# A change to a kernel

A Trainium2 kernel in raw Bass. Each change is traced through the code before it is run; then its result is given, and at the end why.

## The inputs

From the reference program:

~~~python
D_MODEL = 1024
BATCH = 1
SEQ = 512
DEPTH = 2
HEAD_DIM = 64
ROPE_THETA = 10000.0
NORM_EPS = 1e-6
D_FF = 4 * D_MODEL
Q_BLOCK = 128
A_HEADS = D_MODEL // (2 * HEAD_DIM)
IDX_HEADS = 4
DSA_TOPK = 256
B_HEADS = D_MODEL // (2 * HEAD_DIM)
B_KV_GROUPS = 2
CMP_BLOCK = 32
CMP_STRIDE = 16
CMP_HIDDEN = 256
SLC_BLOCK = 64
SLC_TOPN = 16
WINDOW = 512
C_HEADS = D_MODEL // (2 * HEAD_DIM)
EVEN_SPLITS = (A_HEADS * HEAD_DIM, HEAD_DIM, HEAD_DIM, IDX_HEADS * HEAD_DIM, HEAD_DIM, IDX_HEADS, B_HEADS * HEAD_DIM, 6 * B_KV_GROUPS * HEAD_DIM, 3 * B_HEADS)
EVEN_IN = sum(EVEN_SPLITS)
EVEN_MIX = (A_HEADS + B_HEADS) * HEAD_DIM
ODD_MIX = C_HEADS * 2 * HEAD_DIM
ODD_IN = 3 * ODD_MIX
DEPTH_2 = 1
GRID_W = 64
N_META = 16
EPS = 1e-6
NA_HEADS = 8
NA_HEAD_DIM = 64
NA_WIDTH = NA_HEADS * NA_HEAD_DIM
NA_WIN_H = 8
NA_WIN_W = 16
HG_HEADS = 4
HG_DK = 128
HG_DV = 128
HG_KDIM = HG_HEADS * HG_DK
HG_VDIM = HG_HEADS * HG_DV
HG_CHUNK = 16
D_FF_2 = 4 * D_MODEL
IN_COLS = sum(IN_SPLIT)
def setup_inputs(seed=0):
    out = dict(first_inputs(seed))
    for name, value in second_inputs(seed + 1).items():
        if name != "x":
            out[name + "_2"] = value
    return out
def setup_inputs(seed=0):
    import zlib
    import numpy as np
    out = dict(_drawn_inputs(seed))
    spreads = {}
    factors = {'even_cmp_pe': 7.324,
     'odd_lambda': 8.0,
     'hg_norm_2': 3.653,
     'na_rpb_2': 8.0,
     'hg_lb_logits_2': 5.391}
    for name, (base, spread) in spreads.items():
        noise = np.random.default_rng([zlib.crc32(name.encode()), seed]).standard_normal(out[name].shape)
        drawn = base * np.exp(spread * noise) if base else spread * noise
        out[name] = jnp.asarray(drawn.astype(out[name].dtype))
    for name, factor in factors.items():
        out[name] = (out[name] * factor).astype(out[name].dtype)
    return out
~~~

## The kernel

This version passes the check below. Parts that the changes do not touch are left out, as marked.

~~~python
import math
from contextlib import ExitStack
import numpy as np
import concourse.bass as bass
from concourse import mybir
F32 = mybir.dt.float32
BF16 = mybir.dt.bfloat16
U8 = mybir.dt.uint8
R32 = mybir.dt.float32r
ALU = mybir.AluOpType
ACT = mybir.ActivationFunctionType
AX = mybir.AxisListType
T = 512
D = 1024
NT = 4
KT = 8
META = 16
# ... lines 18 to 65 left out
class Signal:
# ... lines 67 to 69 left out
    def next(self, *names):
        self.n += self.by
        for name in names:
            assert Signal.counting or self.n <= self.values[name], name
            if Signal.counting:
                self.values[name] = self.n
        return self.sem, self.by
    def at(self, name):
        return self.sem, 1 if Signal.counting else self.values[name]
    def now(self, back=0):
        return self.sem, max(self.n - back * self.by, 1)
# ... lines 81 to 86 left out
def run(*programs):
    for p in programs:
        for _ in p:
            pass
def beside(main, other, n):
    for _ in main:
        for _ in range(n):
            next(other, None)
        yield
    for _ in other:
        yield
def build(nc, ins, out):
    ctx = ExitStack()
    with ctx:
        def sb(name, shape, dt=F32):
            return ctx.enter_context(nc.sbuf_tensor(name, shape, dt))[tuple(slice(None) for _ in shape)]
# ... lines 103 to 107 left out
        banks = ctx.enter_context(nc.psum_tensor("banks", [128, 8, 512], F32))[:, :, :]
        bank = [banks[:, i, :] for i in range(8)]
        h = sb("h", [128, NT, D])
        rows = sb("rows", [NROWS, 128])
        ident = sb("k_c_ident", [128, 128])
# ... lines 113 to 121 left out
        WH = [sb(f"wh{i}", [128, 2048], R32) for i in range(2)]
        WL = [sb(f"wl{i}", [128, 2048], R32) for i in range(2)]
        ARENA = 17920
        arena_at = nc.sbuf_base
        big = sb("big", [128, ARENA])
        hTr = nc.alloc_sbuf_tensor_at("hTr", [128, 16384], R32, offset=arena_at)[:, :]
        cols = sb("cols", [128, 128])
# ... lines 129 to 136 stand in the diff
        cosT = sb("k_c_cos", [128, T])
        sinT = sb("k_c_sin", [128, T])
        rotm = sb("k_c_rot", [128, 128])
# ... lines 140 to 143 left out
        winm = sb("k_c_win", [128, 64])
        lb = sb("lb", [128, 2, 2, 4])
        xs = [big[:, ARENA - (i + 1) * D:ARENA - i * D] for i in range(NT)]
        def region(at, shape):
            n = int(np.prod(shape[1:]))
            assert at + n <= ARENA, (at, shape)
            v = big[0:shape[0], at:at + n]
            return v.rearrange("p (a b) -> p a b", b=shape[2]) if len(shape) == 3 else v
        def regions(at, *shapes):
            views = []
            for shape in shapes:
                views.append(region(at, shape))
                at += int(np.prod(shape[1:]))
            return views, at
# ... lines 158 to 165 left out
        win_in, zero_in, pad_in = signal("win_in", 16), signal("zero_in", 16), signal("pad_in", 16)
        bias_in = [signal(f"bias_in{i}", 16) for i in range(2)]
        hgain_in, stored = signal("hgain_in", 16), signal("stored", 16)
        p_mm, p_turn, p_rot = signal("p_mm"), signal("p_turn"), signal("p_rot")
        p_score, p_flip, p_out, p_cmp, p_hg = [signal(n) for n in ("p_score", "p_flip", "p_out", "p_cmp", "p_hg")]
        a_hi, a_sq, a_part, a_keep, a_rope = [signal(n) for n in ("a_hi", "a_sq", "a_part", "a_keep", "a_rope")]
        a_up, a_exp, a_flip, a_misc, a_hg = [signal(n) for n in ("a_up", "a_exp", "a_flip", "a_misc", "a_hg")]
        v_lo, v_add, v_part, v_keep, v_rope = [signal(n) for n in ("v_lo", "v_add", "v_part", "v_keep", "v_rope")]
        v_norm, v_up, v_max, v_prob, v_top = [signal(n) for n in ("v_norm", "v_up", "v_max", "v_prob", "v_top")]
        v_misc, v_hg = signal("v_misc"), signal("v_hg")
        g_pow, g_cos, g_up, g_misc, g_hg = [signal(n) for n in ("g_pow", "g_cos", "g_up", "g_misc", "g_hg")]
# ... lines 177 to 185 left out
        def tm_piece(key, name, k0, c0, raw=False):
# ... lines 187 to 191 left out
        for k0 in (0, 4):
# ... lines 193 to 206 left out
        for c in range(2):
            src = ins["even_w_out"][:, c * 512:(c + 1) * 512]
# ... lines 209 to 253 left out
        def take(pe, key):
            kts, ncols, _, raw = SPEC[key]
            if Signal.counting:
                ORDER.append(key)
                if not raw:
                    SPLITS.append(key)
            if raw:
                pe.wait_ge(*piece_in[ORDER.index(key) % 2].at(key))
                return stage_of(key).rearrange("p (k n) -> p k n", n=ncols)
            pe.wait_ge(*v_lo.at(key))
            return [x.rearrange("p (k n) -> p k n", n=ncols) for x in halves_of(key)]
        at_split = {}
        def split(e, key, ahead=1):
# ... lines 267 to 284 left out
        engine = {}
# ... lines 286 to 297 left out
        def products(pe, outp, pairs, start, stop):
            n = len(pairs)
            for k, (lh, ll, rh, rl) in enumerate(pairs):
                for m, (x, y) in enumerate(((lh, rh), (lh, rl), (ll, rh))):
                    t = pe.matmul(outp, x, y, start=(start and k == 0 and m == 0), stop=(stop and k == n - 1 and m == 2))
            return t
        def tokens(k, t0, n):
            if t0 == T:
                return uMh[:, k, 0:n], uMl[:, k, 0:n]
            return uTh[:, k, t0:t0 + n], uTl[:, k, t0:t0 + n]
        def fm(pe, outp, w, c0, tag, n0=0, n=T):
            wh, wl = w
            for k in range(KT):
                if tag is not None:
                    pe.wait_ge(*v_part.at((tag, k)))
                t = products(pe, outp, [(wh[:, k, c0:c0 + 128], wl[:, k, c0:c0 + 128], *tokens(k, n0, n))],
                             k == 0, k == KT - 1)
            return t
        def tm(pe, outp, w, t0, part, ncols, k0):
            wh, wl = w
            return products(pe, outp, [(*tokens(k0 + k, t0, part), wh[:, k, 0:ncols], wl[:, k, 0:ncols])
                                       for k in range(4)], k0 == 0, k0 == 4)
# ... lines 320 to 336 left out
        def act_norm(act, tag, gname, g0):
            act.wait_ge(*v_misc.at("cols"))
            for k in range(KT):
                act.wait_ge(*p_turn.at((tag, k)))
                act.activation(uTh[:, k, 0:T], bank[k], ACT.Copy, scale=col(gname, g0 + k)).then_inc(*a_part.next((tag, k)))
            yield
# ... lines 343 to 350 left out
        def dve_norm_twice(dve, tag, gname, g0):
# ... lines 352 to 374 left out
        def pool_norm(pool, tag, twice=False):
            for i in range(NT):
                pool.wait_ge(*v_norm.at((tag, "ms", i)))
                pool.tensor_tensor(nrm[:, i, 5:6], nrm[:, i, 4:5], half[:, 0:1], ALU.pow).then_inc(*g_pow.next((tag, i)))
                if twice:
                    pool.wait_ge(*v_norm.at((tag, "ms2", i)))
                    pool.tensor_tensor(nrm[:, i, 8:9], nrm[:, i, 7:8], half[:, 0:1], ALU.pow).then_inc(
                        *g_pow.next((tag, "2", i)))
            yield
        def pe_add(pe, tag, lhs, nk, ready, free, banks=range(8)):
# ... lines 385 to 400 left out
        def act_add(act, tag, nk, norm=None, gain=False, scratch=None):
# ... lines 402 to 415 left out
        def dve_add(dve, tag, nk, norm=None, gain=False, banks=range(8)):
# ... lines 417 to 494 left out
                def free(pe, c, i):
                    if q < 3:
                        pe.wait_ge(*a_up.at((tag, "relu", q + 1, c * 4 + i)))
                    else:
                        pe.wait_ge(*v_add.at(((tag, "down", 2), c, i)))
# ... lines 500 to 517 left out
        def pool_mlp(pool, tag):
            for q in range(4):
                yield from pool_up(pool, tag, q)
# ... lines 521 to 603 left out
        (qaT, kaT, va, qiT, kiT, qbT, kcT, ksT, vsb, kwT, vcT, vw), at = regions(
            0, [128, 4, T], [128, T], [128, 4, 64], [128, 2, T], [128, T], [128, 4, T], [128, T], [128, T],
            [128, 4, 128], [128, T], [128, T], [128, 4, 128])
# ... lines 607 to 610 left out
        (X_0, X_1, cH, cG, w2s, kcc, vcc), _ = regions(X0, [128, 2, T], [128, 2, T], [128, 4, 62], [128, 4, 62],
                                                      [128, 4, 64], [128, 32], [128, 8, 64])
        X = (X_0, X_1)
# ... lines 614 to 1131 left out
            def free(pe, c, i):
                if c:
                    pe.wait_ge(*v_part.at(("dsa", 3)))
                elif i == 0:
                    pe.wait_ge(*v_rope.at("qa3"))
                else:
                    pe.wait_ge(*a_exp.at(("even", N_UNITS - 1 if i == 3 else N_UNITS - 2, 1)))
            return pe_add(pe, ("out0",), lhs, 8, ready, free, OUT0_BANKS)
        (QT, KTt, V, OQ, lm, lamb, lv, subg, PD0, PD1, PD2, TD0, TD1), _ = regions(
            0, [128, 8, T], [128, 8, T], [128, 4, D], [128, 2, T], [128, 128], [128, 256], [128, 4], [128, 1],
            [128, 528], [128, 528], [128, 528], [128, 528], [128, 528])
# ... lines 1143 to 1223 left out
            dve.tensor_tensor(uMl, meta_y, uMh.bitcast(F32), ALU.subtract).then_inc(*v_part.next("meta"))
# ... lines 1225 to 1308 left out
        def dve_dr(dve):
            for m in range(len(DR) + 1):
# ... lines 1311 to 1313 left out
                if m:
                    name, _, _, dest, _ = DR[m - 1]
# ... lines 1316 to 1350 left out
        def dve_diff_max(dve, n):
            hh, i = DIFF[n]
            for c in range(2):
                dve.wait_ge(*p_score.at(("diff", n, c)))
                dve.tensor_reduce(small[n % 16][:, c:c + 1], diff_bank(n, c)[:, 0:(i + 1) * 128], AX.X, ALU.max,
                                  negate=True).then_inc(*v_max.next(("diff", n, c)))
        def act_diff_exp(act, n):
            hh, i = DIFF[n]
            w, m = (i + 1) * 128, small[n % 16]
            for c in range(2):
# ... lines 1361 to 1366 left out
                act.activation(diff_p(n, c)[:, 0:w], diff_bank(n, c)[:, 0:w], ACT.Exp, bias=m[:, c:c + 1],
                               accum_out=m[:, 2 + c:3 + c]).then_inc(*a_exp.next(("diff", n, c)))
# ... lines 1369 to 1457 left out
        def pe_diff(pe):
            N = len(DIFF)
# ... lines 1460 to 1475 left out
        def act_diff(act):
            N = len(DIFF)
# ... lines 1478 to 1493 left out
        def dve_diff(dve):
            N = len(DIFF)
# ... lines 1496 to 1521 left out
        def pe_out1(pe):
# ... lines 1523 to 1526 left out
            def free(pe, c, i):
                if c:
                    pe.wait_ge(*v_part.at(("rows", 7)))
                elif i < 2:
                    pe.wait_ge(*v_rope.at("dq7"))
# ... lines 1532 to 1542 stand in the diff
            for f in range(4):
                if f % 2 == 0:
                    w = take(pe, ("nq", f // 2))
                t = fm(pe, bank[f % 4], w, f % 2 * 128, "n4" if f == 0 else None)
                t.then_inc(*p_mm.next(("nq", f), *([("free", ("nq", f // 2))] if f % 2 else [])))
                yield
        def dve_nq(dve):
            for f in range(4):
# ... lines 1551 to 1556 stand in the diff
            for f in range(4):
                if f % 2 == 0:
                    split("act", ("nq", f // 2))
                else:
                    act.wait_ge(*p_mm.at(("nq", f)))
                    act.activation(nq[:, f, :], bank[f][:, ::-1], ACT.Copy, scale=0.125).then_inc(*a_keep.next(("nq", f)))
                yield
        def kept(f, name):
            return (a_keep if f % 2 else v_keep).at((name, f))
        def pe_nk(pe):
            for f in range(4):
                if f % 2 == 0:
                    w = take(pe, ("nk", f // 2))
                pe.wait_ge(*kept(f, "nq"))
                fm(pe, bank[f], w, f % 2 * 128, None).then_inc(*p_mm.next(("nk", f)))
                t = fm(pe, bank[4 + f][:, 0:META], w, f % 2 * 128, None, T, META)
                t.then_inc(*p_mm.next(("nk", f, "meta"), *([("free", ("nk", f // 2))] if f % 2 else [])))
                yield
        def dve_nk(dve):
            for f in range(4):
                if f % 2 == 0:
# ... lines 1578 to 1584 stand in the diff
                if f % 2 == 0:
                    split("act", ("nk", f // 2))
# ... lines 1587 to 1635 stand in the diff
            pool.dma_start(pad.rearrange("h a b -> (h a) b"), ins["c_zero"]).then_inc(*zero_in.next("zero"))
            pool.wait_ge(*zero_in.at("zero"))
# ... lines 1638 to 1767 stand in the diff
            sets = []
            for d in range(2):
                views, at = regions(at, *[[128, T if c == 1 or (c == 0 and d) else T + META] for c in range(3)])
                sets.append(views)
            FQK.append(sets)
        assert at <= HG1
# ... lines 1774 to 1777 left out
        def dve_bounds(dve):
            dve.tensor_tensor(lb[:, :, 0, :], lg[:, :, 1, :], lg[:, :, 0, :], ALU.subtract)
            dve.tensor_tensor(lb[:, :, 1, :], lg[:, :, 0, :], lg[:, :, 1, :], ALU.subtract).then_inc(*v_hg.next("lb0"))
            dve.wait_ge(*a_hg.at("lb"))
            dve.tensor_scalar(lb, lb, 1.0, None, ALU.add).then_inc(*v_hg.next("lb1"))
            dve.wait_ge(*v_hg.now())
            dve.reciprocal(lb, lb).then_inc(*v_hg.next("lb"))
            yield
        def act_bounds(act):
# ... lines 1787 to 1854 stand in the diff
        def pe_z_free(pe, hd, x):
            n = 4 * hd + x - 2
            if n < 0:
                pe.wait_ge(*v_hg.at(("hq", 3)))
            elif n % 4 == 3:
                pe.wait_ge(*v_hg.at((n // 4, "diag")))
            else:
                pe.wait_ge(*a_hg.at((n // 4, "k", n % 4)))
        def pe_gates(pe, hd):
            wh, wl = take(pe, ("z", hd))
            for x, (d, c0, n) in enumerate(GATES):
                b = z_bank(hd, x)[:, 0:n]
                pe_z_free(pe, hd, x)
                for k in range(KT):
# ... lines 1869 to 1871 left out
                    if k == KT - 1:
                        t.then_inc(*p_mm.next(("z", hd, x), *([("free", ("z", hd))] if x == 2 else [])))
# ... lines 1874 to 1889 left out
        def act_gates(act, hd):
            split("act", ("z", hd))
            for x, (d, c0, n) in enumerate(GATES):
                F_, Q_, K_ = FQK[hd % 2][d]
# ... lines 1894 to 1913 left out
        def dve_gates(dve, hd):
            split("dve", ("z", hd))
            for x, (d, c0, n) in enumerate(GATES):
                F_, Q_, K_ = FQK[hd % 2][d]
# ... lines 1918 to 1936 left out
        def pool_gates(pool, hd):
            for x in range(3):
# ... lines 1939 to 1943 left out
                if x == 2:
                    F_, Q_, K_ = FQK[hd % 2][0]
# ... lines 1946 to 1958 left out
        def pe_levels(pe, hd):
            for li in range(7):
                for d in range(2):
                    F_, Q_, K_ = FQK[hd % 2][d]
# ... lines 1963 to 1993 left out
        def pool_levels(pool, hd):
            for li in range(7):
                for d in range(2):
# ... lines 1997 to 2002 left out
                    qv = pairs(Q_, T, m)[:, :, qs, :]
# ... lines 2004 to 2132 left out
            dve.tensor_tensor(oh, oh, r.unsqueeze(2).to_broadcast([128, 4, 128]), ALU.mult).then_inc(*v_hg.next((hd, "on")))
# ... lines 2134 to 2253 left out
        def pe_out2(pe):
            def ready(pe, g):
                pe.wait_ge(*v_part.at(("mix", g * 4 + 3)))
            def free(pe, c, i):
                pe.wait_ge(*v_part.at(("mix", 3)))
# ... lines 2259 to 2297 left out
        def pe_program(pe):
            pe.wait_ge(*rows_in.at("rows"))
            pe.wait_ge(*ident_in.at("ident"))
            pe.transpose(bank[7][:, 0:NROWS], rows[:, :], ident[0:NROWS, 0:NROWS]).then_inc(*p_turn.next("cols"))
# ... lines 2302 to 2309 left out
            for x in range(3):
                pe_er(pe, *divmod(2 + x, 3))
            run(pe_compressed(pe), pe_even(pe))
            run(pe_norm(pe, "n1"), pe_mlp(pe, "mlp0", "n1"))
# ... lines 2314 to 2320 stand in the diff
        def act_program(act):
            engine["act"], at_split["act"] = act, 0
            run(act_squares(act, "n0"))
            split("act", ORDER[0], 0)
            run(act_norm(act, "n0", "mix_norm_g", 0), act_rope(act, r_index))
# ... lines 2326 to 2331 left out
            act_er(act, 1)
            run(act_even(act), act_add(act, ("out0",), 8, "n1", False, (P[3], P[4])))
            run(act_norm(act, "n1", "mlp_norm_g", 0), act_mlp(act, "mlp0", "n2"))
# ... lines 2335 to 2342 stand in the diff
            run(act_norm(act, "n5", "norm_mlp_2", 0), act_mlp(act, "mlp2", "final"))
        def dve_program(dve):
            engine["dve"], at_split["dve"] = dve, 0
# ... lines 2346 to 2356 left out
            split("dve", ("w1", 1, 1))
            dve_gelu(dve)
            run(dve_compressed(dve), dve_even(dve), dve_add(dve, ("out0",), 8, "n1", False, OUT0_BANKS))
            run(dve_norm(dve, "n1", "mlp_norm_g", 0), dve_mlp(dve, "mlp0", "n2"))
            run(dve_norm(dve, "n2", "mix_norm_g", 8), dve_meta(dve), dve_values(dve), dve_lambda(dve))
# ... lines 2362 to 2369 stand in the diff
            run(dve_norm(dve, "n5", "norm_mlp_2", 0), dve_mlp(dve, "mlp2", "final"), dve_final(dve))
        def pool_program(pool):
            pool.dma_start(big[:, X0 + 1792:X0 + 1920], ins["c_causal"]).then_inc(*masks_in.next("masks"))
            pool.dma_start(big[:, X0 + 1920:X0 + 2048], ins["c_cmp"]).then_inc(*masks_in.next("masks"))
            pool.wait_ge(*v_misc.at("half"))
            run(pool_norm(pool, "n0"))
            pool.wait_ge(*masks_in.at("masks"))
            pool.wait_ge(*ident_in.at("ident"))
            pool.tensor_copy(causal, big[:, X0 + 1792:X0 + 1920])
            pool.tensor_copy(cmpm, big[:, X0 + 1920:X0 + 2048])
            pool.tensor_copy(identb, ident).then_inc(*g_misc.next("masks"))
            pool.wait_ge(*piece_in[1].at(ORDER[1]))
            pool.dma_start(big[:, X0:X0 + 1792], ins["c_lev"]).then_inc(*lev_in.next("lev"))
            pool.wait_ge(*lev_in.at("lev"))
            pool.tensor_copy(lev, big[:, X0:X0 + 1792]).then_inc(*g_misc.next("lev"))
# ... lines 2385 to 2390 left out
            run(pool_norm(pool, "n1"), pool_mlp(pool, "mlp0"), pool_norm(pool, "n2"), pool_lambda(pool))
            run(pool_meta(pool), pool_diff(pool))
# ... lines 2393 to 2400 stand in the diff
            pool.wait_ge(*p_turn.at(("n5", 7)))
            pool.dma_start(fgain, bass.AP(ins["norm_final_2"].tensor, 0, [[0, 128], [1, D]])).then_inc(*gain_in.next("final"))
            run(pool_mlp(pool, "mlp2"), pool_norm(pool, "final"))
# ... lines 2404 to 2428 left out
def kernel(**inputs):
# ... lines 2430 to 2435 left out
    for n, a in arrays.items():
        ins[n] = nc.dram_tensor(n, a.shape, mybir.dt.from_np(a.dtype), kind="ExternalInput").ap()
# ... lines 2438 to 2448 left out
~~~

## The check

Each version is built for the chip and then run in the instruction-level simulator with its race detector on. The run must end, and the outputs must be finite and agree with the reference within bounds. A version can fail by a data race, a semaphore race, a deadlock, NaN or inf, wrong values, a read of memory that it has not written, or a refusal by the build. The simulator fills memory that was never written with NaN and refuses most reads of bytes that still belong to an earlier tile.

## Change 1, to the kernel above

~~~diff
--- before.py
+++ after.py
@@ -129,8 +129,10 @@
         lev = sb("lev", [128, 14 * 128], U8)
         nrm = sb("nrm", [128, NT, 16])
         small = [sb(f"sm{i}", [128, 16]) for i in range(16)]
-        P = [sb(f"p{i}", [128, 528]) for i in range(5)]
-        TT = [sb(f"t{i}", [128, 528]) for i in range(4)]
+        PP = sb("p", [128, 5, 528])
+        TP = sb("t", [128, 4, 528])
+        P = [PP[:, i, :] for i in range(5)]
+        TT = [TP[:, i, :] for i in range(4)]
         q_at = nc.sbuf_base
         Q = [sb(f"q{i}", [128, D]) for i in range(2)]
         Qr = nc.alloc_sbuf_tensor_at("qr", [128, 2 * D], R32, offset=q_at)[:, :]
@@ -1532,11 +1534,12 @@
                 else:
                     pe.wait_ge(*a_exp.at(("diff", 31, 1)))
             return pe_add(pe, ("out1",), lhs, 8, ready, free, OUT1_BANKS)
-        (nq, nk, nv, nbr), at = regions(0, [128, 4, T], [128, 4, T + META], [128, 4, T], [128, 2, 896])
+        (nq, nk, nv, nbr), at = regions(0, [128, 4, T], [128, 4, T + 2 * META], [128, 4, T], [128, 2, 896])
         HG0 = 2048
         HG1 = max(at, HG0 + 7040)
         (hv, hsg, hq, nvm, hvm, ST, oh), _ = regions(
             HG1, [128, 4, T], [128, 4, T], [128, 4, T], [META, T], [META, T], [128, 8, 128], [128, 4, 128])
+        na_third = region(HG1 + 3 * 4 * T + 2 * T, [128, 2, T + META])
         onT, ohT = nq, hq
         pad = nc.dram_tensor("pad", (8, 15, 128), F32, kind="Internal").ap()
         def pe_nq(pe):
@@ -1551,6 +1554,9 @@
                 if f % 2 == 0:
                     split("dve", ("nq", f // 2))
                     dve.wait_ge(*p_mm.at(("nq", f)))
+                    if f == 0:
+                        dve.memset(nk[:, :, T:T + 2 * META], 0.0).then_inc(*v_keep.next("nk zero"))
+                        dve.wait_ge(*v_keep.now())
                     dve.tensor_scalar(nq[:, f, :], bank[f][:, ::-1], 0.125, None, ALU.mult).then_inc(*v_keep.next(("nq", f)))
                 yield
         def act_nq(act):
@@ -1578,7 +1584,10 @@
                     split("dve", ("nk", f // 2))
                     dve.wait_ge(*p_mm.at(("nk", f, "meta")))
                     dve.tensor_copy(nk[:, f, 0:T], bank[f])
-                    dve.tensor_copy(nk[:, f, T:T + META], bank[4 + f][:, 0:META]).then_inc(*v_keep.next(("nk", f)))
+                    for g in range(2):
+                        s = slice(g * 64, (g + 1) * 64)
+                        t = dve.tensor_copy(nk[s, f, T + g * META:T + (g + 1) * META], bank[4 + f][s, 0:META])
+                    t.then_inc(*v_keep.next(("nk", f)))
                 yield
         def act_nk(act):
             for f in range(4):
@@ -1587,49 +1596,42 @@
                 else:
                     act.wait_ge(*p_mm.at(("nk", f, "meta")))
                     act.activation(nk[:, f, 0:T], bank[f], ACT.Copy)
-                    act.activation(nk[:, f, T:T + META], bank[4 + f][:, 0:META], ACT.Copy).then_inc(*a_keep.next(("nk", f)))
-                yield
-        TOK_BANKS = {"nv": (0, 1, 2, 3, 4), "hv": (5, 6, 7, 0, 1), "hg": (2, 3, 4, 5)}
-        def pe_tok(pe, tag, free):
-            bks = TOK_BANKS[tag]
+                    act.wait_ge(*v_keep.at("nk zero"))
+                    for g in range(2):
+                        s = slice(g * 64, (g + 1) * 64)
+                        t = act.activation(nk[s, f, T + g * META:T + (g + 1) * META], bank[4 + f][s, 0:META], ACT.Copy)
+                    t.then_inc(*a_keep.next(("nk", f)))
+                yield
+        def pe_nv(pe):
             for k0 in (0, 4):
-                w = take(pe, (tag, k0))
-                for i, b in enumerate(bks):
+                w = take(pe, ("nv", k0))
+                for i in range(NT + 1):
+                    part = 128 if i < NT else META
                     if k0 == 0:
-                        free(pe, i)
-                    part = 128 if i < NT else META
-                    t = tm(pe, bank[b][0:part, :], w, i * 128, part, 512, k0)
-                    names = [(tag, i)] if k0 else []
-                    if i == len(bks) - 1:
-                        names.append(("free", (tag, k0)))
+                        pe.wait_ge(*kept(i % 4, "nk"))
+                    t = tm(pe, bank[i][0:part, :], w, i * 128, part, 512, k0)
+                    names = [("nv", i)] if k0 else []
+                    if i == NT:
+                        names.append(("free", ("nv", k0)))
                     if names:
                         t.then_inc(*p_mm.next(*names))
             yield
-        def pe_nv(pe):
-            def free(pe, i):
-                pe.wait_ge(*kept(i if i < 4 else 0, "nk"))
-            return pe_tok(pe, "nv", free)
-        def keep_bank(tag, i):
-            dest, meta = {"nv": (nv, nvm), "hv": (hv, hvm)}[tag]
-            b = bank[TOK_BANKS[tag][i]]
-            return (dest[:, i, :], b) if i < NT else (meta, b[0:META, :])
-        def act_tok(act, tag):
+        def act_nv(act):
             for k0 in (0, 4):
-                split("act", (tag, k0))
+                split("act", ("nv", k0))
             for i in (1, 3):
-                dest, b = keep_bank(tag, i)
-                act.wait_ge(*p_mm.at((tag, i)))
-                act.activation(dest, b, ACT.Copy).then_inc(*a_keep.next((tag, i)))
-            yield
-        def dve_tok(dve, tag):
+                act.wait_ge(*p_mm.at(("nv", i)))
+                act.activation(nv[:, i, :], bank[i], ACT.Copy).then_inc(*a_keep.next(("nv", i)))
+            yield
+        def dve_nv(dve):
             for k0 in (0, 4):
-                split("dve", (tag, k0))
+                split("dve", ("nv", k0))
             for i in (0, 2, 4):
-                dest, b = keep_bank(tag, i)
-                dve.wait_ge(*p_mm.at((tag, i)))
-                dve.tensor_copy(dest, b).then_inc(*v_keep.next((tag, i)))
-            yield
-        NB = [nbr[:, i, :] for i in range(2)]
+                dve.wait_ge(*p_mm.at(("nv", i)))
+                dve.tensor_copy(nv[:, i, :] if i < NT else nvm, bank[i] if i < NT else bank[i][0:META, :]).then_inc(
+                    *v_keep.next(("nv", i)))
+            yield
+        NB = [nbr[:, 0, :], nbr[:, 1, :], Q[1][:, 0:896], big[:, at:at + 896]]
         def pool_pad(pool):
             pool.wait_ge(*p_turn.at(("n4", 7)))
             pool.dma_start(winm, ins["c_win"]).then_inc(*win_in.next("win"))
@@ -1638,130 +1640,221 @@
             pool.dma_start(pad[:, :, 48:79], ins["na_rpb_2"].rearrange("o h a b -> (o h) a b")).then_inc(*pad_in.next("pad"))
             pool.wait_ge(*pad_in.at("pad"))
             yield
-        def pool_bias(pool):
-            for hh in range(8):
-                b = NB[hh % 2]
-                if hh >= 2:
-                    pool.wait_ge(*v_max.at(("na", (hh - 2) * 4 + 3, "s")))
-                for e2 in range(2):
-                    src = bass.AP(pad.tensor, hh * 15 * 128 + e2 * 128, [[1, 64], [128, 14], [1, 64]])
-                    pool.dma_start(b[e2 * 64:(e2 + 1) * 64, :].rearrange("p (a b) -> p a b", b=64), src).then_inc(
-                        *bias_in[hh % 2].next(("bias", hh)))
-                if hh == 0:
-                    pool.wait_ge(*win_in.at("win"))
-                pool.wait_ge(*bias_in[hh % 2].at(("bias", hh)))
-                bv = b.rearrange("p (a b) -> p a b", b=64)
-                pool.tensor_tensor(bv, bv, winm.unsqueeze(1).to_broadcast([128, 14, 64]), ALU.add).then_inc(
-                    *g_misc.next(("bias", hh)))
-                yield
-        NA = [(hh, i) for hh in range(8) for i in range(NT)]
-        def na_p(n):
-            return P[n % 5]
-        def na_rows(hh):
-            return slice((hh % 2) * 64, (hh % 2) * 64 + 64)
+        def pool_bias(pool, hh):
+            b = NB[hh % 4]
+            if hh >= 4:
+                pool.wait_ge(*v_max.at(("na", (hh // 2 - 2) * 4 + 3, "s")))
+            elif hh == 2:
+                pool.wait_ge(*v_norm.at(("n4", 3)))
+            for e2 in range(2):
+                src = bass.AP(pad.tensor, hh * 15 * 128 + e2 * 128, [[1, 64], [128, 14], [1, 64]])
+                pool.dma_start(b[e2 * 64:(e2 + 1) * 64, :].rearrange("p (a b) -> p a b", b=64), src).then_inc(
+                    *bias_in[hh % 2].next(("bias", hh)))
+            if hh == 0:
+                pool.wait_ge(*win_in.at("win"))
+            pool.wait_ge(*bias_in[hh % 2].at(("bias", hh)))
+            bv = b.rearrange("p (a b) -> p a b", b=64)
+            pool.tensor_tensor(bv, bv, winm.unsqueeze(1).to_broadcast([128, 14, 64]), ALU.add).then_inc(
+                *g_misc.next(("bias", hh)))
+        NA = [(f, i) for f in range(4) for i in range(NT)]
+        JOBS = [("hq", f) for f in range(4)] + [("hv", i) for i in range(NT + 1)] + [("hg", i) for i in range(NT)]
+        NA_STEPS = len(NA) + 3
+        JOBS_AT = [[] for _ in range(NA_STEPS)]
+        for x in range(2 * len(JOBS)):
+            JOBS_AT[x * (NA_STEPS - 1) // (2 * len(JOBS))].append(divmod(x, 2))
+        job_w = {}
+        def job_bank(jb):
+            kind, x = JOBS[jb]
+            return bank[6 + jb % 2][0:META, :] if x == NT else bank[6 + jb % 2]
+        def job_kept(jb):
+            return (a_keep if jb % 2 else v_keep).at(("job", jb))
+        def pe_job(pe, jb, hf):
+            kind, x = JOBS[jb]
+            if hf == 0:
+                pe.wait_ge(*(job_kept(jb - 2) if jb >= 2 else kept(2 + jb, "nk")))
+            names = [("job", jb)] if hf else []
+            if kind == "hq":
+                if hf == 0 and x % 2 == 0:
+                    job_w[kind] = take(pe, (kind, x // 2))
+                wh, wl = job_w[kind]
+                s = slice(x % 2 * 128, (x % 2 + 1) * 128)
+                t = products(pe, job_bank(jb), [(wh[:, k, s], wl[:, k, s], *tokens(k, 0, T))
+                                                for k in range(hf * 4, hf * 4 + 4)], hf == 0, hf == 1)
+                if hf and x % 2:
+                    names.append(("free", (kind, x // 2)))
+            else:
+                if x == 0:
+                    job_w[kind, hf] = take(pe, (kind, hf * 4))
+                t = tm(pe, job_bank(jb), job_w[kind, hf], x * 128, 128 if x < NT else META, 512, hf * 4)
+                if jb + 1 == len(JOBS) or JOBS[jb + 1][0] != kind:
+                    names.append(("free", (kind, hf * 4)))
+            if names:
+                t.then_inc(*p_mm.next(*names))
+        def job_dest(jb):
+            kind, x = JOBS[jb]
+            return hvm if x == NT else {"hq": hq, "hv": hv, "hg": hsg}[kind][:, x, :]
+        def act_job(act, jb):
+            if jb % 2:
+                act.wait_ge(*p_mm.at(("job", jb)))
+                act.activation(job_dest(jb), job_bank(jb), ACT.Copy).then_inc(*a_keep.next(("job", jb)))
+        def dve_job(dve, jb):
+            if jb % 2 == 0:
+                dve.wait_ge(*p_mm.at(("job", jb)))
+                dve.tensor_copy(job_dest(jb), job_bank(jb)).then_inc(*v_keep.next(("job", jb)))
+        def jobs_done(n):
+            return [jb for jb, hf in JOBS_AT[n - 1] if hf] if 0 < n <= NA_STEPS else []
+        def split_jobs(name, n):
+            for jb, hf in JOBS_AT[n] if n < NA_STEPS else ():
+                kind, x = JOBS[jb]
+                if hf == 0 and kind == "hq" and x % 2 == 0:
+                    split(name, (kind, x // 2))
+                elif hf == 0 and kind != "hq" and x == 0:
+                    split(name, (kind, 0))
+        NP = [PP[:, 0:2, :], PP[:, 2:4, :], na_third]
+        def na_pair(n):
+            return NP[n % 3]
+        def na_turned(n):
+            return TP[:, 2 * (n % 2):2 * (n % 2) + 2, 0:T]
+        def na_meta(n):
+            return P[4][0:META, (n % 2) * 256:(n % 2 + 1) * 256]
+        NA_META = bank[2][:, 0:2 * META]
+        NA_META_T = bank[2][0:META, 256:512]
         def pe_na_scores(pe, n):
-            hh, i = NA[n]
-            p, f = na_rows(hh), hh // 2
-            qv = nq[p, f, T - (i + 1) * 128:T - i * 128]
-            b0, b1 = bank[2 * n % 4], bank[(2 * n + 1) % 4]
+            f, i = NA[n]
             if n == 0:
-                for x in range(4):
+                for x in range(3):
                     pe.wait_ge(*kept(x, "nv"))
-                pe.wait_ge(*v_keep.at(("nv", 4)))
+            else:
+                pe.wait_ge(*v_max.at(("na", n - 1, "s")))
+            qv = [nq[g * 64:(g + 1) * 64, f, T - (i + 1) * 128:T - i * 128] for g in range(2)]
+            for g in range(2):
+                pe.matmul(bank[g], qv[g], nk[g * 64:(g + 1) * 64, f, 0:T], start=True, stop=True)
             if n >= 2:
-                pe.wait_ge(*v_max.at(("na", n - 2, "s")))
-            pe.matmul(b0, qv, nk[p, f, 0:T], start=True, stop=True)
-            pe.matmul(b1[:, 0:META], qv, nk[p, f, T:T + META], start=True, stop=True).then_inc(*p_score.next(("na", n)))
+                pe.wait_ge(*v_misc.at(("na", n - 2)))
+            pe.matmul(NA_META, nq[:, f, T - (i + 1) * 128:T - i * 128], nk[:, f, T:T + 2 * META],
+                      start=True, stop=True).then_inc(*p_score.next(("na", n)))
         def dve_na_max(dve, n):
-            hh, i = NA[n]
-            q, m = na_p(n), small[n % 16]
+            f, i = NA[n]
+            q, m = na_pair(n), small[n % 16]
             o = (6 - 2 * i) * 64
             dve.wait_ge(*p_score.at(("na", n)))
             if i == 0:
-                dve.wait_ge(*g_misc.at(("bias", hh)))
-            if n >= 5:
-                dve.wait_ge(*p_flip.at(("na", n - 5)))
-            dve.tensor_tensor(q[:, 0:T], bank[2 * n % 4], NB[hh % 2][:, o:o + T], ALU.add)
-            dve.tensor_copy(q[:, T:T + META], bank[(2 * n + 1) % 4][:, 0:META]).then_inc(*v_max.next(("na", n, "s")))
+                dve.wait_ge(*g_misc.at(("bias", 2 * f + 1)))
+            if n >= 3:
+                dve.wait_ge(*p_flip.at(("na", n - 3)))
+            for g in range(2):
+                dve.tensor_tensor(q[:, g, 0:T], bank[g], NB[(2 * f + g) % 4][:, o:o + T], ALU.add)
+            dve.tensor_copy(q[:, :, T:T + META], NA_META.rearrange("p (g n) -> p g n", g=2)).then_inc(
+                *v_max.next(("na", n, "s")))
             dve.wait_ge(*v_max.now())
-            dve.tensor_reduce(m[:, 0:1], q, AX.X, ALU.max, negate=True).then_inc(*v_max.next(("na", n)))
+            dve.tensor_reduce(m[:, 0:2], q, AX.X, ALU.max, negate=True).then_inc(*v_max.next(("na", n)))
         def act_na_exp(act, n):
-            q, m = na_p(n), small[n % 16]
+            q, m = na_pair(n), small[n % 16]
             act.wait_ge(*v_max.at(("na", n)))
-            act.activation(q, q, ACT.Exp, bias=m[:, 0:1], accum_out=m[:, 1:2]).then_inc(*a_exp.next(("na", n)))
+            for g in range(2):
+                act.activation(q[:, g, :], q[:, g, :], ACT.Exp, bias=m[:, g:g + 1], accum_out=m[:, 2 + g:3 + g]).then_inc(
+                    *a_exp.next(("na", n, g)))
         def dve_na_prob(dve, n):
-            q, m = na_p(n), small[n % 16]
-            dve.wait_ge(*a_exp.at(("na", n)))
-            dve.reciprocal(m[:, 2:3], m[:, 1:2]).then_inc(*v_prob.next(("na", n, "r")))
+            q, m = na_pair(n), small[n % 16]
+            dve.wait_ge(*a_exp.at(("na", n, 1)))
+            dve.reciprocal(m[:, 4:6], m[:, 2:4]).then_inc(*v_prob.next(("na", n, "r")))
             dve.wait_ge(*v_prob.now())
-            dve.tensor_scalar(q, q, m[:, 2:3], None, ALU.mult).then_inc(*v_prob.next(("na", n)))
+            for g in range(2):
+                t = dve.tensor_scalar(q[:, g, :], q[:, g, :], m[:, 4 + g:5 + g], None, ALU.mult)
+            t.then_inc(*v_prob.next(("na", n)))
         def pe_na_flip(pe, n):
-            q = na_p(n)
+            q = na_pair(n)
             pe.wait_ge(*v_prob.at(("na", n)))
-            if n >= 1:
+            if n:
                 pe.wait_ge(*a_flip.at(("na", n - 1)))
                 pe.wait_ge(*v_misc.at(("na", n - 1)))
-            for k in range(4):
-                pe.transpose(bank[4][:, k * 128:(k + 1) * 128], q[:, k * 128:(k + 1) * 128], ident)
-            pe.transpose(bank[5][0:META, 0:128], q[:, T:T + META], ident).then_inc(*p_flip.next(("na", n)))
+            else:
+                pe.wait_ge(*kept(3, "nv"))
+                pe.wait_ge(*v_keep.at(("nv", 4)))
+            for g in range(2):
+                for k in range(4):
+                    s = slice(k * 128, (k + 1) * 128)
+                    pe.transpose(bank[3 + g][:, s], q[:, g, s], ident)
+            if n + 1 < len(NA):
+                pe.wait_ge(*v_max.at(("na", n + 1, "s")))
+            for g in range(2):
+                t = pe.transpose(NA_META_T[:, g * 128:(g + 1) * 128], q[:, g, T:T + META], ident)
+            t.then_inc(*p_flip.next(("na", n)))
         def act_na_flip(act, n):
             act.wait_ge(*p_flip.at(("na", n)))
             if n >= 2:
                 act.wait_ge(*p_out.at(("na", n - 2)))
-            act.activation(TT[2 * n % 4][:, 0:T], bank[4], ACT.Copy).then_inc(*a_flip.next(("na", n)))
+            act.activation(na_turned(n), banks[:, 3:5, :], ACT.Copy).then_inc(*a_flip.next(("na", n)))
         def dve_na_flip(dve, n):
             dve.wait_ge(*p_flip.at(("na", n)))
             if n >= 2:
                 dve.wait_ge(*p_out.at(("na", n - 2)))
-            dve.tensor_copy(TT[(2 * n + 1) % 4][0:META, 0:128], bank[5][0:META, 0:128]).then_inc(*v_misc.next(("na", n)))
+            dve.tensor_copy(na_meta(n), NA_META_T).then_inc(*v_misc.next(("na", n)))
         def pe_na_out(pe, n):
-            hh, i = NA[n]
-            f = hh // 2
-            o = bank[6 + f % 2][na_rows(hh), T - (i + 1) * 128:T - i * 128]
+            f, i = NA[n]
             pe.wait_ge(*a_flip.at(("na", n)))
             pe.wait_ge(*v_misc.at(("na", n)))
-            if f >= 2 and n % 8 == 0:
-                pe.wait_ge(*a_keep.at(("on", f - 2)))
+            if i == 0:
+                pe.wait_ge(*(a_keep.at(("on", f - 1)) if f else kept(1, "nk")))
+            o = [bank[5][g * 64:(g + 1) * 64, T - (i + 1) * 128:T - i * 128] for g in range(2)]
             for k in range(4):
-                pe.matmul(o, nv[:, k, hh * 64:hh * 64 + 64], TT[2 * n % 4][:, k * 128:(k + 1) * 128],
-                          start=(k == 0), stop=False)
-            t = pe.matmul(o, nvm[:, hh * 64:hh * 64 + 64], TT[(2 * n + 1) % 4][0:META, 0:128], start=False, stop=True)
+                for g in range(2):
+                    hh = 2 * f + g
+                    pe.matmul(o[g], nv[:, k, hh * 64:hh * 64 + 64], na_turned(n)[:, g, k * 128:(k + 1) * 128],
+                              start=(k == 0), stop=False)
+            for g in range(2):
+                hh = 2 * f + g
+                t = pe.matmul(o[g], nvm[:, hh * 64:hh * 64 + 64], na_meta(n)[:, g * 128:(g + 1) * 128], start=False, stop=True)
             t.then_inc(*p_out.next(("na", n)))
         def act_na_out(act, n):
-            hh, i = NA[n]
-            if n % 8 == 7:
-                f = hh // 2
+            f, i = NA[n]
+            if i == 3:
                 act.wait_ge(*p_out.at(("na", n)))
-                act.activation(onT[:, f, :], bank[6 + f % 2][:, ::-1], ACT.Copy).then_inc(*a_keep.next(("on", f)))
+                act.activation(onT[:, f, :], bank[5][:, ::-1], ACT.Copy).then_inc(*a_keep.next(("on", f)))
         def pe_na(pe):
             N = len(NA)
-            for n in range(N + 6):
-                if n >= 6:
-                    pe_na_out(pe, n - 6)
-                if 0 <= n - 4 < N:
-                    pe_na_flip(pe, n - 4)
+            for n in range(NA_STEPS):
+                jobs = list(JOBS_AT[n])
+                if jobs:
+                    pe_job(pe, *jobs.pop(0))
+                if n >= 3:
+                    pe_na_out(pe, n - 3)
+                for jb, hf in jobs:
+                    pe_job(pe, jb, hf)
+                if 0 <= n - 2 < N:
+                    pe_na_flip(pe, n - 2)
                 if n < N:
                     pe_na_scores(pe, n)
                 yield
         def act_na(act):
             N = len(NA)
-            for n in range(N + 6):
-                if n >= 6:
-                    act_na_out(act, n - 6)
-                if 0 <= n - 4 < N:
-                    act_na_flip(act, n - 4)
+            for n in range(NA_STEPS + 1):
+                for jb in jobs_done(n):
+                    act_job(act, jb)
                 if 0 <= n - 1 < N:
                     act_na_exp(act, n - 1)
+                if 0 <= n - 3 < N:
+                    act_na_out(act, n - 3)
+                if 0 <= n - 2 < N:
+                    act_na_flip(act, n - 2)
+                if n == 0:
+                    split_jobs("act", 0)
+                split_jobs("act", n + 1)
                 yield
         def dve_na(dve):
             N = len(NA)
-            for n in range(N + 6):
-                if 0 <= n - 4 < N:
-                    dve_na_flip(dve, n - 4)
-                if 0 <= n - 3 < N:
-                    dve_na_prob(dve, n - 3)
+            for n in range(NA_STEPS + 1):
+                if 0 <= n - 2 < N:
+                    dve_na_prob(dve, n - 2)
                 if 0 <= n - 1 < N:
                     dve_na_max(dve, n - 1)
+                for jb in jobs_done(n):
+                    dve_job(dve, jb)
+                if 0 <= n - 2 < N:
+                    dve_na_flip(dve, n - 2)
+                if n == 0:
+                    split_jobs("dve", 0)
+                split_jobs("dve", n + 1)
                 yield
         FQK, at = [], HG0
         for s in range(2):
@@ -1787,68 +1880,39 @@
             act.wait_ge(*v_hg.at("lb0"))
             act.activation(lb, lb, ACT.Exp).then_inc(*a_hg.next("lb"))
             yield
-        def pe_hv(pe):
-            def free(pe, i):
-                if i == 0:
-                    pe.wait_ge(*a_keep.at(("on", 3)))
-            return pe_tok(pe, "hv", free)
-        def pe_hg(pe):
-            return pe_tok(pe, "hg", lambda pe, i: pe.wait_ge(*v_keep.at(("hv", 0))) if i == 3 else None)
         hgain = Q[0][:, 0:T]
         def pool_gain(pool):
             pool.wait_ge(*a_hg.at("lb"))
             pool.dma_start(hgain, bass.AP(ins["hg_norm_2"].tensor, 0, [[0, 128], [1, T]])).then_inc(*hgain_in.next("hgain"))
             yield
+        def act_silu(act):
+            for f in range(4):
+                act.wait_ge(*job_kept(f))
+                act.wait_ge(*p_flip.at(("na", 15)))
+                act.activation(P[f][:, 0:T], hq[:, f, :], ACT.Sigmoid).then_inc(*a_hg.next(("hq", f)))
+            yield
+        def dve_silu(dve):
+            for f in range(4):
+                dve.wait_ge(*a_hg.at(("hq", f)))
+                dve.tensor_tensor(hq[:, f, :], P[f][:, 0:T], hq[:, f, :], ALU.mult).then_inc(*v_hg.next(("hq", f)))
+            yield
         def act_gain(act):
-            for k0 in (0, 4):
-                split("act", ("hg", k0))
             for i in range(NT):
-                act.wait_ge(*p_mm.at(("hg", i)))
-                act.activation(P[i][:, 0:T], bank[TOK_BANKS["hg"][i]], ACT.Sigmoid).then_inc(*a_hg.next(("hg", i)))
+                act.wait_ge(*job_kept(9 + i))
+                act.wait_ge(*p_out.at(("na", 15)))
+                act.activation(TT[i][:, 0:T], hsg[:, i, :], ACT.Sigmoid).then_inc(*a_hg.next(("hg", i)))
             yield
         def dve_gain(dve):
-            for k0 in (0, 4):
-                split("dve", ("hg", k0))
             for i in range(NT):
                 dve.wait_ge(*a_hg.at(("hg", i)))
-                dve.tensor_tensor(P[i][:, 0:T], P[i][:, 0:T], bank[TOK_BANKS["hg"][i]], ALU.mult).then_inc(
-                    *v_hg.next(("silu", i)))
+                dve.tensor_tensor(hsg[:, i, :], TT[i][:, 0:T], hsg[:, i, :], ALU.mult).then_inc(*v_hg.next(("silu", i)))
             yield
         def pool_silu_gain(pool):
             pool.wait_ge(*hgain_in.at("hgain"))
             for i in range(NT):
                 pool.wait_ge(*v_hg.at(("silu", i)))
-                pool.tensor_tensor(hsg[:, i, :], P[i][:, 0:T], hgain, ALU.mult).then_inc(*g_hg.next(("hsg", i)))
-            yield
-        HQ_P = (4, 0, 1, 2)
-        def pe_hq(pe):
-            for f in range(4):
-                if f % 2 == 0:
-                    w = take(pe, ("hq", f // 2))
-                if f == 0:
-                    pe.wait_ge(*kept(3, "hv"))
-                    pe.wait_ge(*v_keep.at(("hv", 4)))
-                if f == 2:
-                    pe.wait_ge(*v_hg.at(("silu", 1)))
-                t = fm(pe, bank[f], w, f % 2 * 128, None)
-                t.then_inc(*p_mm.next(("hq", f), *([("free", ("hq", f // 2))] if f % 2 else [])))
-                yield
-        def act_hq(act):
-            for f in range(4):
-                if f % 2 == 0:
-                    split("act", ("hq", f // 2))
-                act.wait_ge(*p_mm.at(("hq", f)))
-                if f:
-                    act.wait_ge(*g_hg.at(("hsg", f - 1)))
-                act.activation(P[HQ_P[f]][:, 0:T], bank[f], ACT.Sigmoid).then_inc(*a_hg.next(("hq", f)))
-                yield
-        def dve_hq(dve):
-            for f in range(4):
-                if f % 2 == 0:
-                    split("dve", ("hq", f // 2))
-                dve.wait_ge(*a_hg.at(("hq", f)))
-                dve.tensor_tensor(hq[:, f, :], P[HQ_P[f]][:, 0:T], bank[f], ALU.mult).then_inc(*v_hg.next(("hq", f)))
-                yield
+                pool.tensor_tensor(hsg[:, i, :], hsg[:, i, :], hgain, ALU.mult).then_inc(*g_hg.next(("hsg", i)))
+            yield
         GATES = ((0, 0, T), (0, T, META), (1, 0, T))
         def z_bank(hd, x):
             return bank[(4 * hd + x) % 2]
@@ -2314,7 +2378,6 @@
             run(pe_norm(pe, "n2"), pe_values(pe), pe_meta_columns(pe), pe_diff(pe))
             run(pe_norm(pe, "n3"), pe_mlp(pe, "mlp1", "n3"))
             run(pe_norm(pe, "n4"), pe_nq(pe), pe_nk(pe), pe_nv(pe), pe_na(pe))
-            run(pe_hv(pe), pe_hg(pe), pe_hq(pe))
             run(heads_of(lambda hd: pe_gates(pe, hd), lambda hd: pe_levels(pe, hd), lambda hd: pe_rest(pe, hd)))
             run(beside(pe_mixing(pe, 0), pe_rest(pe, 3), 2), pe_mixing(pe, 1), pe_out2(pe))
             run(pe_norm(pe, "n5"), pe_mlp(pe, "mlp2", "n5"))
@@ -2335,8 +2398,8 @@
             run(act_norm(act, "n2", "mix_norm_g", 8), act_meta(act), act_values(act), act_lambda(act), act_meta_columns(act))
             run(act_diff(act), act_add(act, ("out1",), 8, "n3"))
             run(act_norm(act, "n3", "mlp_norm_g", 8), act_mlp(act, "mlp1", "n4", True))
-            run(act_norm(act, "n4", "norm_mix_2", 0), act_nq(act), act_nk(act), act_tok(act, "nv"), act_na(act))
-            run(act_bounds(act), act_tok(act, "hv"), act_gain(act), act_hq(act))
+            run(act_norm(act, "n4", "norm_mix_2", 0), act_nq(act), act_nk(act), act_nv(act), act_bounds(act), act_na(act))
+            run(act_silu(act), act_gain(act))
             run(heads_of(lambda hd: act_gates(act, hd), lambda hd: iter(range(14)), lambda hd: act_rest(act, hd)))
             run(beside(act_mixing(act, 0), act_rest(act, 3), 2), act_mixing(act, 1), act_mixed(act))
             run(act_add(act, ("out2",), 8, "n5"))
@@ -2362,8 +2425,8 @@
             run(dve_meta_columns(dve), dve_meta_rest(dve))
             run(dve_diff(dve), dve_add(dve, ("out1",), 8, "n3", False, OUT1_BANKS))
             run(dve_norm(dve, "n3", "mlp_norm_g", 8), dve_mlp(dve, "mlp1", "n4", True))
-            run(dve_norm_twice(dve, "n4", "norm_mix_2", 0), dve_nq(dve), dve_nk(dve), dve_tok(dve, "nv"), dve_na(dve))
-            run(dve_bounds(dve), dve_tok(dve, "hv"), dve_gain(dve), dve_hq(dve))
+            run(dve_norm_twice(dve, "n4", "norm_mix_2", 0), dve_nq(dve), dve_nk(dve), dve_nv(dve), dve_bounds(dve), dve_na(dve))
+            run(dve_silu(dve), dve_gain(dve))
             run(heads_of(lambda hd: dve_gates(dve, hd), lambda hd: dve_levels(dve, hd), lambda hd: dve_rest(dve, hd)))
             run(beside(dve_mixing(dve, 0), dve_rest(dve, 3), 2), dve_mixing(dve, 1), dve_mixed(dve))
             run(dve_add(dve, ("out2",), 8, "n5"))
@@ -2393,8 +2456,12 @@
             run(pool_norm(pool, "n3"))
             pool.wait_ge(*p_turn.at(("n3", 7)))
             pool.dma_start(fgain, bass.AP(ins["final_norm_g"].tensor, 0, [[0, 128], [1, D]])).then_inc(*gain_in.next("fg"))
-            run(pool_mlp(pool, "mlp1"), pool_norm(pool, "n4", True), pool_pad(pool), pool_bias(pool))
-            run(pool_gain(pool), pool_silu_gain(pool))
+            run(pool_mlp(pool, "mlp1"), pool_norm(pool, "n4", True), pool_pad(pool))
+            for hh in range(8):
+                pool_bias(pool, hh)
+                if hh == 1:
+                    run(pool_gain(pool))
+            run(pool_silu_gain(pool))
             run(heads_of(lambda hd: pool_gates(pool, hd), lambda hd: pool_levels(pool, hd), lambda hd: pool_rest(pool, hd)))
             run(pool_rest(pool, 3), pool_mixing(pool))
             run(pool_norm(pool, "n5"))
~~~

### Trace

1. Hunks in order.
- P and TT become slices of `PP` [128,5,528] and `TP` [128,4,528].
- `nk` grows to T+32 per f. `na_third` is added in the arena.
- `dve_nq` zeroes the nk meta columns under "nk zero"; both nk writers place meta per head.
- `pe_tok` is replaced by `pe_nv` on banks 0-4.
- Bias gets four buffers NB.
- The hq, hv and hg projections become JOBS on banks 6/7, interleaved with attention.
- Attention goes by head pairs: scores in banks 0, 1 and 2, turns in 3, 4 and 2, output in 5.
- Silu and gain work from SBUF through P and TT.
- The five programs are reordered; `pool_gain` runs after bias 1.

2. Space. 2048 + 4·544 (2176) + 2048 + 1792 gives `at` = 8064, so HG1 = max(8064, 9088) = 9088, unchanged. NB[3] is 8064..8960, below HG1. hv, hsg and hq end at 15232, nvm at 15744, hvm at 16256. `na_third` is 16256..17312, below 17920, over ST and part of oh only. PP and TP hold the same bytes as nine 2112-byte tiles. `at` is rebound later for FQK, but NB was sliced before that.

3. Is the zero in nk ordered with the meta copies? The memset follows `p_mm.at(("nq", 0))`, so mlp1's matmuls over that arena are behind it in PE order. DVE then waits `v_keep.now()`, and ACT waits `v_keep.at("nk zero")`. Head 1 fills partitions 64-127, columns T+16..T+31; the other halves stay zero. Thus `NA_META` = nq[:, f].T @ nk[:, f, T:T+32] gives head 0 in columns 0-15 and head 1 in 16-31, summed over 128 rows.

4. First use of each bank. nv bank 4 waits kept(0,"nk"), the reader of meta bank 4. Scores 0 waits nv 0, 1, 2; flip 0 waits nv 3 and 4; out 0 waits kept(1,"nk") for bank 5; jobs 0 and 1 wait kept(2) and kept(3) for banks 6 and 7. Every bank has its last reader waited for.

5. Bank 2 carries both score meta and turned meta. Can PE write it under a DVE read? At PE step 4, flip 2 runs before scores 4. Flip 2 waits `v_max.at(("na", 3, "s"))`, after DVE read score meta 3. Scores 4 writes meta only after `v_misc.at(("na", 2))`, after DVE read turned meta 2. At step 17, flip 15 skips the v_max wait, but `v_prob` of 15 lies after it in DVE order. Nothing there accumulates, so the bits cleared by a start are harmless.

6. Bank 5 interleaves two open groups, o[0] on partitions 0-63 and o[1] on 64-127. The Trainium skill's PSUM page says groups in different quadrants of one bank are independent; a start clears bits only over quadrants its output touches. Finished 128-column blocks keep their data. For f=1, i=0, PE waits `a_keep.at(("on", 0))`, so ACT has emptied the bank.

7. Rotating SBUF. q is NP[n%3]; DVE waits p_flip of n-3 before rewriting. TP and P[4] have two halves each, rewritten after p_out of n-2. na_meta lies in P[4], outside NP's P[0..3]. ACT reads `banks[:, 3:5, :]` as two free rows of 512 into [128,2,512]; shapes agree, and flip n+1 waits a_flip n. The reduce gives [128,2], all 528 columns of each row having been written; small is 16 deep for 16 values of n.

8. Jobs by hand: x·18//26 puts x=0,1 in step 0; 2 in 1; 3,4 in 2; 5 in 3; 6,7 in 4; 8 in 5; 16,17 in 11; 25 in 17. A job needs its bank two jobs back, x-3, at least two steps earlier; the copy runs one iteration after the finish. Job (3,0) at step 4 needs job 1, finished at step 2 and kept by ACT at iteration 3. The range of 20 iterations drains step 17 at iteration 18.

9. `split_jobs` never names ("hv", 4) or ("hg", 4). Are those halves ever produced? `split(e, key, ahead=1)` and the counter `at_split` suggest that the next key is split too; its body is left out. The seen call `split("act", ORDER[0], 0)` fits that reading. Taking it so, does splitting ahead deadlock?

10. Split ("hq",1) at iteration 1 also makes ("hv",0), needing ("hq",0) free: job (1,1), the first item of PE step 2. Before it PE needs only scores 1, whose `v_max` of 0 comes earlier in DVE iteration 1. No cycle. Split ("hv",0) at iteration 4 needs ("hq",1) free, from (3,1) in step 4 after out 1; out 1 needs a_flip and v_misc of 1, both from iteration 3. Split ("hg",0) at iteration 11 needs (8,0) and (8,1) in step 11 around out 8, whose needs, a_flip 8 and on 1, come at iteration 10. The loops close.

11. Within an iteration: DVE runs prob n-2, max n-1, jobs, then flip n-2. PE step n flip n-2 wants v_prob n-2 and v_max n-1, both earlier in that DVE iteration. ACT's act_na_out n-3 wants p_out at step n, which needs a_flip n-3 from iteration n-1. Nothing waits forward.

12. Bias. Head 4 reuses NB[0] after `v_max` of n=3, head 6 NB[2] after n=7; these are the last reads of pairs 0 and 1. Head 2 writes Q[1] after p_turn n4 7 and v_norm ("n4",3); that v_norm name is set in lines left out. hgain in Q[0] waits a_hg "lb", behind norm n4 on ACT and, through lb0, on DVE. bias_in has one head in flight per semaphore, since pool waits each.

13. Overwriting nq by onT: act_na_out of f waits p_out at i=3, after all of f's scores in PE order. act_silu overwrites P[0..3] after p_flip 15; act_gain overwrites TT after p_out 15. Both wait `job_kept` for the raw input. Pool multiplies hsg after v_hg silu and hgain_in.

14. The removed kept("hv") waits: does PE read hv before its copies land? Jobs 6 to 10 wait the copies of 4 to 8 for their banks, so hv and hvm are complete for PE. Gates wait `v_hg.at(("hq", 3))`, and z's DVE split follows dve_gain, so banks 0-7 are drained. Readers of ST, oh and P in pe_rest and the gates lie partly in lines left out.

15. Weighing: no printed line gives a fault. The riskiest access is bank 2, shared by score meta and turned meta; `pe.wait_ge(*v_max.at(("na", n + 1, "s")))` and `v_misc.at(("na", n - 2))` close it. The remaining doubt is the unseen body of split and the hidden later users of P, TT and ST. The forecast is a pass.

Verdict before the run: it passes the check (chance of passing: 82 in 100).

### Result

The version passed the check.

## Why change 1 passed

A near version failed with a data race:

~~~text
PsumBankConflict: PSUM bank conflict (core 0): DVE READ(banks) and the earlier PE WRITE(banks) both use PSUM bank 2, partitions 0-31, and nothing orders them: the earlier instruction is PE instruction #6352 and engine DVE is only synchronized with PE instructions through #6349.
Prior Instruction I-10932 :  PE Matmult out=[dt.float32@banks_set+1024:[[4096, 128], [1, 32]]] in=[dt.float32@big_set+2560:[[17920, 128], [1, 32]], dt.float32@big_set+256:[[17920, 128], [1, 128]]] start_tensor_calc=True stop_tensor_calc=True tile_size=(128, 128) tile_position=(0, 0)  update:S[p_score]++1
[cut]
~~~

From that version to this one (the hunks that bear on the fault; 3 others are left out):

~~~diff
--- before.py
+++ after.py
@@ -1540,4 +1540,5 @@
         (hv, hsg, hq, nvm, hvm, ST, oh), _ = regions(
             HG1, [128, 4, T], [128, 4, T], [128, 4, T], [META, T], [META, T], [128, 8, 128], [128, 4, 128])
+        na_third = region(HG1 + 3 * 4 * T + 2 * T, [128, 2, T + META])
         onT, ohT = nq, hq
         pad = nc.dram_tensor("pad", (8, 15, 128), F32, kind="Internal").ap()
@@ -1728,4 +1730,6 @@
             for g in range(2):
                 pe.matmul(bank[g], qv[g], nk[g * 64:(g + 1) * 64, f, 0:T], start=True, stop=True)
+            if n >= 2:
+                pe.wait_ge(*v_misc.at(("na", n - 2)))
             pe.matmul(NA_META, nq[:, f, T - (i + 1) * 128:T - i * 128], nk[:, f, T:T + 2 * META],
                       start=True, stop=True).then_inc(*p_score.next(("na", n)))
@@ -1772,4 +1776,6 @@
                     s = slice(k * 128, (k + 1) * 128)
                     pe.transpose(bank[3 + g][:, s], q[:, g, s], ident)
+            if n + 1 < len(NA):
+                pe.wait_ge(*v_max.at(("na", n + 1, "s")))
             for g in range(2):
                 t = pe.transpose(NA_META_T[:, g * 128:(g + 1) * 128], q[:, g, T:T + META], ident)
@@ -1812,10 +1818,10 @@
                 if jobs:
                     pe_job(pe, *jobs.pop(0))
-                if n >= 2:
-                    pe_na_out(pe, n - 2)
+                if n >= 3:
+                    pe_na_out(pe, n - 3)
                 for jb, hf in jobs:
                     pe_job(pe, jb, hf)
-                if 0 <= n - 1 < N:
-                    pe_na_flip(pe, n - 1)
+                if 0 <= n - 2 < N:
+                    pe_na_flip(pe, n - 2)
                 if n < N:
                     pe_na_scores(pe, n)
@@ -1828,22 +1834,26 @@
                 if 0 <= n - 1 < N:
                     act_na_exp(act, n - 1)
+                if 0 <= n - 3 < N:
+                    act_na_out(act, n - 3)
                 if 0 <= n - 2 < N:
-                    act_na_out(act, n - 2)
-                split_jobs("act", n)
-                if 0 <= n - 1 < N:
-                    act_na_flip(act, n - 1)
+                    act_na_flip(act, n - 2)
+                if n == 0:
+                    split_jobs("act", 0)
+                split_jobs("act", n + 1)
                 yield
         def dve_na(dve):
             N = len(NA)
             for n in range(NA_STEPS + 1):
+                if 0 <= n - 2 < N:
+                    dve_na_prob(dve, n - 2)
                 if 0 <= n - 1 < N:
                     dve_na_max(dve, n - 1)
                 for jb in jobs_done(n):
                     dve_job(dve, jb)
-                if 0 <= n - 1 < N:
-                    dve_na_prob(dve, n - 1)
-                split_jobs("dve", n)
-                if 0 <= n - 1 < N:
-                    dve_na_flip(dve, n - 1)
+                if 0 <= n - 2 < N:
+                    dve_na_flip(dve, n - 2)
+                if n == 0:
+                    split_jobs("dve", 0)
+                split_jobs("dve", n + 1)
                 yield
         FQK, at = [], HG0
~~~

The weak place is PSUM bank 2. `NA_META` (score columns 0-31) and `NA_META_T` (columns 256-511, partitions 0-15) share it, so PE and DVE must alternate there. By the Trainium skill's PSUM page, two engines collide per bank and 32-partition quadrant, even at different columns.

The near version had neither of the two bank 2 waits that the diff adds. Its PE step ran flip n-1, then scores n at once. The message's write is 32 columns wide, from `big_set+2560` (nk, f=0, column T) and `big_set+256` (nq, i=1), so it is the meta matmul of scores 1, instruction #6352. DVE was synchronized through #6349, likely the last transpose of flip 0; two score matmuls fit between. The read is likely `dve_na_flip` for n=0, which waits only `p_flip`.

Here PE step n runs flip n-2, then scores n, and `pe.wait_ge(*v_misc.at(("na", n - 2)))` holds the meta matmul until DVE has copied the turned meta. Since max n-1 now follows prob n-2 on DVE, the opposite overlap also needs closing: `pe.wait_ge(*v_max.at(("na", n + 1, "s")))` (its n is the flip's own index) holds the meta transposes of flip n-2 until score meta n-1 is read. The third pair buffer `na_third` gives the extra stage its own bytes.

On a chip. No chip run of this version is shown, and a pass in the simulator leaves that open.

The trace in hindsight. Step 5 decided it, naming bank 2 and both waits. Step 1 is false in "The five programs are reordered": the diff edits four, `pe_program`, `act_program`, `dve_program` and `pool_program`. Step 2 is false in "over ST and part of oh only": `na_third` at 16256-17312 also overlaps `xs` (13824-17920) and `hTr` (up to 16384). Steps 9 and 10 rest on the left-out body of `split`; step 14 on left-out gate and rest lines, and step 12's v_norm name is set in left-out lines. The pass settles, for the simulator, the doubts about split-ahead and later users of P, TT and ST.

To carry over. When two values used by PE and DVE share one PSUM bank and the pipeline is reordered, check both directions: each PE write must wait for DVE's last read of the other value, even at disjoint columns.
